# Start-up norm with separate square buffers and pair sums shared by two engines, an earlier hand-over of the first modulation quarter to the tensor engine, and value splits kept in the free weight slots

A Trainium2 kernel in raw Bass, reviewed for correctness before it was run.

## The reference

~~~python
import jax, jax.numpy as jnp
from jax import lax
import numpy as np
D_MODEL = 1024
BATCH = 1
SEQ = 512
DEPTH = 1
D_MIX = D_MODEL
CONV_CH = D_MIX // 2
CONV_GROUPS = 8
CONV_K = 3
ATT_HEADS = 8
ATT_W = D_MIX - CONV_CH
HEAD_DIM = ATT_W // ATT_HEADS
Q_BLOCK = 128
PROJ_COLS = 3 * CONV_CH + 3 * ATT_W + ATT_HEADS
PEER_HEADS = 8
N_KEYS = 128
N_EXPERTS = N_KEYS * N_KEYS
PEER_TOPK = 16
D_KEY = 256
TOKEN_CHUNK = 128
EPS = 1e-6
kernel_name = "hymba_conv_fox_peer_adaln_block"
def rms_norm(x, g):
    xf = x.astype(jnp.float32)
    y = xf * lax.rsqrt(jnp.mean(xf * xf, axis=-1, keepdims=True) + EPS)
    return (y * g.astype(jnp.float32)).astype(x.dtype)
def modulate(h, shift, scale):
    return h * (1 + scale[:, None, :]) + shift[:, None, :]
def short_gated_conv(conv_b, conv_c, conv_h, conv_w):
    z = conv_c * conv_h
    kern = conv_w.reshape(CONV_K, 1, CONV_CH)
    zc = lax.conv_general_dilated(z, kern, window_strides=(1,), padding=[(CONV_K - 1, 0)],
                                  dimension_numbers=('NWC', 'WIO', 'NWC'),
                                  feature_group_count=CONV_CH)
    return conv_b * zc
def forgetting_attention(q, k, v, log_f):
    _, S_, _, hd = q.shape
    Ft = jnp.cumsum(log_f, axis=1).transpose(0, 2, 1)
    scale = hd ** -0.5
    outs = []
    for i in range(S_ // Q_BLOCK):
        st = i * Q_BLOCK
        en = st + Q_BLOCK
        logits = jnp.einsum('bqhd,bkhd->bhqk', q[:, st:en], k[:, :en]) * scale
        bias = Ft[:, :, st:en, None] - Ft[:, :, None, :en]
        mask = jnp.arange(en)[None, :] <= jnp.arange(st, en)[:, None]
        logits = jnp.where(mask, logits + bias, -jnp.inf)
        p = jax.nn.softmax(logits, axis=-1)
        outs.append(jnp.einsum('bhqk,bkhd->bqhd', p, v[:, :en]))
    return jnp.concatenate(outs, axis=1)
def peer_ffn(h, w_q, sk1, sk2, eu, ev):
    B_, S_, D = h.shape
    q = (h @ w_q).astype(jnp.float32).reshape(B_, S_, PEER_HEADS, 2, D_KEY // 2)
    s1 = jnp.einsum('bshd,nd->bshn', q[..., 0, :], sk1.astype(jnp.float32))
    s2 = jnp.einsum('bshd,nd->bshn', q[..., 1, :], sk2.astype(jnp.float32))
    v1, i1 = lax.top_k(s1, PEER_TOPK)
    v2, i2 = lax.top_k(s2, PEER_TOPK)
    cand_s = (v1[..., :, None] + v2[..., None, :]).reshape(B_, S_, PEER_HEADS, PEER_TOPK * PEER_TOPK)
    cand_i = (i1[..., :, None] * N_KEYS + i2[..., None, :]).reshape(B_, S_, PEER_HEADS, PEER_TOPK * PEER_TOPK)
    top_s, pos = lax.top_k(cand_s, PEER_TOPK)
    eidx = jnp.take_along_axis(cand_i, pos, axis=-1)
    g = jax.nn.softmax(top_s, axis=-1)
    n_chunks = (B_ * S_) // TOKEN_CHUNK
    hc = h.reshape(n_chunks, TOKEN_CHUNK, D)
    ic = eidx.reshape(n_chunks, TOKEN_CHUNK, PEER_HEADS * PEER_TOPK)
    gc = g.reshape(n_chunks, TOKEN_CHUNK, PEER_HEADS * PEER_TOPK)
    def chunk(args):
        ht, it, gt = args
        u = eu[it]
        a = jax.nn.gelu(jnp.einsum('ckd,cd->ck', u, ht).astype(jnp.float32), approximate=False) * gt
        return jnp.einsum('ck,ckd->cd', a.astype(ht.dtype), ev[it])
    out = lax.map(chunk, (hc, ic, gc))
    return out.reshape(B_, S_, D)
def setup_inputs(seed: int = 0) -> dict:
    key = jax.random.key(seed)
    ks = jax.random.split(key, 17)
    nrm = jax.random.normal
    f32 = jnp.float32
    return {
        "x": nrm(ks[0], (BATCH, SEQ, D_MODEL), f32),
        "c": nrm(ks[1], (BATCH, D_MODEL), f32),
        "w_ada": nrm(ks[2], (DEPTH, D_MODEL, 6 * D_MODEL), f32) * (0.5 * D_MODEL ** -0.5),
        "b_ada": 0.01 * nrm(ks[3], (DEPTH, 6 * D_MODEL), f32),
        "norm1_g": 1.0 + 0.02 * nrm(ks[4], (DEPTH, D_MODEL), f32),
        "w_in": nrm(ks[5], (DEPTH, D_MODEL, PROJ_COLS), f32) * D_MODEL ** -0.5,
        "b_fgate": jax.random.uniform(ks[6], (DEPTH, ATT_HEADS), f32, 1.0, 4.0),
        "conv_w": nrm(ks[7], (DEPTH, CONV_K, CONV_CH), f32) * CONV_K ** -0.5,
        "q_norm_g": 1.0 + 0.02 * nrm(ks[8], (DEPTH, HEAD_DIM), f32),
        "k_norm_g": 1.0 + 0.02 * nrm(ks[9], (DEPTH, HEAD_DIM), f32),
        "w_out": nrm(ks[10], (DEPTH, D_MIX, D_MODEL), f32) * D_MIX ** -0.5,
        "norm2_g": 1.0 + 0.02 * nrm(ks[11], (DEPTH, D_MODEL), f32),
        "w_peer_q": nrm(ks[12], (DEPTH, D_MODEL, PEER_HEADS * D_KEY), f32) * D_MODEL ** -0.5,
        "sub_keys_1": nrm(ks[13], (DEPTH, N_KEYS, D_KEY // 2), f32) * (D_KEY // 2) ** -0.5,
        "sub_keys_2": nrm(ks[14], (DEPTH, N_KEYS, D_KEY // 2), f32) * (D_KEY // 2) ** -0.5,
        "expert_u": nrm(ks[15], (DEPTH, N_EXPERTS, D_MODEL), f32) * D_MODEL ** -0.5,
        "expert_v": nrm(ks[16], (DEPTH, N_EXPERTS, D_MODEL), f32) * 0.5,
    }
def reference(x, c, w_ada, b_ada, norm1_g, w_in, b_fgate, conv_w, q_norm_g, k_norm_g,
              w_out, norm2_g, w_peer_q, sub_keys_1, sub_keys_2, expert_u, expert_v):
    B_, S_, _ = x.shape
    cuts = [CONV_CH, 2 * CONV_CH, 3 * CONV_CH, 3 * CONV_CH + ATT_W,
            3 * CONV_CH + 2 * ATT_W, 3 * CONV_CH + 3 * ATT_W]
    for l in range(DEPTH):
        mod = jax.nn.silu(c) @ w_ada[l] + b_ada[l]
        sh1, sc1, g1, sh2, sc2, g2 = jnp.split(mod, 6, axis=-1)
        h = modulate(rms_norm(x, norm1_g[l]), sh1, sc1)
        p = h @ w_in[l]
        cb, cc, ch, q, k, v, fg = jnp.split(p, cuts, axis=-1)
        y_conv = short_gated_conv(cb, cc, ch, conv_w[l])
        q = rms_norm(q.reshape(B_, S_, ATT_HEADS, HEAD_DIM), q_norm_g[l]).astype(jnp.float32)
        k = rms_norm(k.reshape(B_, S_, ATT_HEADS, HEAD_DIM), k_norm_g[l]).astype(jnp.float32)
        v = v.reshape(B_, S_, ATT_HEADS, HEAD_DIM).astype(jnp.float32)
        log_f = jax.nn.log_sigmoid((fg + b_fgate[l]).astype(jnp.float32))
        y_att = forgetting_attention(q, k, v, log_f).reshape(B_, S_, ATT_W).astype(x.dtype)
        y = jnp.concatenate([y_conv, y_att], axis=-1) @ w_out[l]
        x = x + g1[:, None, :] * y
        h2 = modulate(rms_norm(x, norm2_g[l]), sh2, sc2)
        y2 = peer_ffn(h2, w_peer_q[l], sub_keys_1[l], sub_keys_2[l], expert_u[l], expert_v[l])
        x = x + g2[:, None, :] * y2
    return x
_drawn_inputs = setup_inputs
def setup_inputs(seed=0):
    import zlib
    import numpy as np
    out = dict(_drawn_inputs(seed))
    spreads = {}
    factors = {'b_ada': 3.659,
     'norm1_g': 4.715,
     'q_norm_g': 64.0,
     'k_norm_g': 64.0,
     'norm2_g': 39.632,
     'b_fgate': 16.799}
    for name, (base, spread) in spreads.items():
        noise = np.random.default_rng([zlib.crc32(name.encode()), seed]).standard_normal(out[name].shape)
        drawn = base * np.exp(spread * noise) if base else spread * noise
        out[name] = __import__('jax').numpy.asarray(drawn.astype(out[name].dtype))
    for name, factor in factors.items():
        out[name] = (out[name] * factor).astype(out[name].dtype)
    return out
~~~

## The kernel before

This version passed the check below.

Parts that the change does not touch are left out, as marked.

~~~python
from contextlib import ExitStack
import concourse.bass as bass
from concourse import mybir
F32 = mybir.dt.float32
F32R = mybir.dt.float32r
BF16 = mybir.dt.bfloat16
U32 = mybir.dt.uint32
ALU = mybir.AluOpType
ACT = mybir.ActivationFunctionType
AX = mybir.AxisListType
P = 128
D = 1024
T = 512
DK = D // P
TT = T // P
HEADS = 8
HD = 64
CT = 4
TOPK = 16
NK = 128
PH = 8
EPS = 1e-6
LOWEST = -3.0e38
MASKED = -1.0e30
RING = 4
LINE = 1024
AREA = 107 * 1024 + 256
C_V, C_Q, C_CONV, C_OUT, C_PEER, C_U, C_E = 0, 4, 12, 24, 32, 48, 176
ADA = 48
LATE_PARTS = (2, 4, 5, 3)
HEAD_TILES = (0, 3, 3, 2, 3, 3, 2, 3)
OUT_TILES = (2, 2, 2, 2, 2, 2, 1, 0)
ADA_RING = 2
ADA_LATE = len(LATE_PARTS) * DK
QUARTERS = 4
QW = D // QUARTERS
ADA_SUMMED = (6, 7, 7, 7)
SCALED_FIRST = 2
SQ_RING = 4
TOK_GROUP = 8
TOK_BLOCK = 32
GROUP = 4
HALF = T // 2
PAIR = TT // 2
ROWS = 8
SPLIT = D // 2
COEFS = 4
COEF_RING = 8
BEHIND = 5
AHEAD = 2
DENSE_ORDER = (4, 5, 6, 7, 0, 1, 2, 3)
TURNED_ORDER = (0, 1, 3, 2)
POOL_LO = 2
PAIRED = 2
U_A2, U_T, U_B, U_C = 31, 33, 36, 100
BODY_CHUNKS = 16
BODY_GROUPS = 8
GROUPS = HALF // TOK_GROUP
BLOCKS = HALF // TOK_BLOCK
TAKE_GROUPS = 8
SCORE_RING = 3
DECAY_RING = 4
SM_C, SM_BADA, SM_G1, SM_G2, SM_CW, SM_GQ, SM_GK, SM_BF = 0, 8, 56, 64, 72, 84, 85, 86
SM_N = SM_BF + 1
def build(nc, x_t, small, w_fg, sub_keys, w_ada, w_front, out_t):
    gelu_dram = nc.dram_tensor("gelu_spill", (PAIR, P, NK // RING, RING * P), F32).ap()
    decay_dram = nc.dram_tensor("decay_rows", (HEADS, T), F32).ap()
    gate_dram = nc.dram_tensor("gate_spill", (NK // GROUP, P, BLOCKS, GROUP * TOK_BLOCK), F32).ap()
    with ExitStack() as ctx:
        def sb(name, shape, dt):
            return ctx.enter_context(nc.sbuf_tensor(name, shape, dt))
        def sem(name):
            return ctx.enter_context(nc.semaphore(name))
# ... lines 74 to 116 left out
        kn = at("kn", 40, [P, CT, T], F32)
        vt = at("vt", 48, [P, TT, T], F32)
        probs = [[at(f"probs{b}_{q}", 56 + 5 * b + q * (q + 1) / 4, [P, (q + 1) * P], F32) for q in range(TT)]
                 for b in range(2)]
        probs_t = [at(f"probs_t{k}", 66 + (0, 2, 3.5, 4.5)[k], [P, T - k * P], F32) for k in range(TT)]
        decay = at("decay", 71, [P, DECAY_RING, T], F32)
        zbuf = at("zbuf", 79, [P, T + 2], F32)
        neg_f = at("neg_f", 68, [HEADS, T], F32)
        sq = at("sq", 85.25, [P, 2, T], F32)
        sq4 = at("sq4", 85.25, [P, SQ_RING, T], F32)
        std = at("std", 91.25, [P, 2, T], F32)
        rstd = at("rstd", 95.25, [P, T], F32)
        scaled = [at(f"scaled{k}", (74, 76, 81.25, 83.25, 85.25, 87.25, 97.25, 99.25)[k], [P, T], F32) for k in range(DK)]
        hfull = at("hfull", 101.25, [P, 2, T], F32)
        sq2 = at("sq2", 56, [P, 2, T], F32)
        sqsum = at("sqsum", 60, [P, T], F32)
        diag = at("diag", 62, [P, TT, P], F32)
        hraw2 = at("hraw2", 70, [P, 2, T], F32)
        ada2 = at("ada2", 83.25, [P, ADA_RING, D], F32)
# ... lines 136 to 157 left out
        esum = at("esum", 101.5, [P, 2, TT * PH], F32)
        gout = at("gout", 0, [P, RING, HALF], F32)
        same_key = at("same_key", 18, [P, 2, TOK_GROUP, NK], BF16)
        onehot = at("onehot", 38, [P, 2, TOK_GROUP, 3 * NK], F32R)
        gblock = at("gblock", 62, [P, 2, NK * TOK_BLOCK], F32)
        values_in = at("values_in", 62, [P, RING, D], F32)
        gates = at("gates", 78, [P, 2, BLOCKS, GROUP * TOK_BLOCK], F32)
        gelus = [gout[:, 2 * t:2 * t + 2, :].rearrange("p s n -> p (s n)") for t in range(PAIR)]
        prod = at("prod", 4, [P, RING, HALF], F32)
        value = at("value", 22, [P, PAIRED, D - SPLIT], F32)
        value_hi = at("value_hi", 26, [P, PAIRED, SPLIT], F32R)
        value_lo = at("value_lo", 14, [P, PAIRED, SPLIT], F32R)
        phi = at("phi", 18, [P, PAIRED, HALF], F32R)
        plo = at("plo", 20, [P, PAIRED, HALF], F32R)
        rows = [at(f"rows{m}", 30 + 4 * m, [P, D], F32) for m in range(ROWS)]
        dense = at("dense", 30, [P, PAIR, D], F32)
        acc = at("acc", 86, [P, PAIR, D], F32)
        coef = at("coef", 94, [P, PAIR, P], F32)
        gate_of = at("gate_of", 95, [P, PAIR, P], F32)
        expert = at("expert", 102, [P, 3, HALF], F32)
        row_at = at("row_at", 105, [P, HALF], U32)
# ... lines 179 to 183 left out
        ps = ctx.enter_context(nc.psum_tensor("ps", [P, 8, 512], F32))
# ... lines 185 to 188 left out
        norm_sums = ps[:, 2, 0:TT]
        squares_so_far = ps[:, 3, :]
        ada_late_so_far = ps[:, 4:6, :].rearrange("p b n -> p (b n)")
        def ada_so_far(q):
            return ps[:, 4 + q % 2, :]
        def ada_pair(q, j):
            return ada1[:, q * DK // 2 + j, :].rearrange("p (k s c) -> p k s c", k=2, s=2)
        def ada_tile(q, k):
            return ada1[:, q * DK // 2 + k // 2, k % 2 * 2 * QW:(k % 2 + 1) * 2 * QW]
        BANK = D // 2
        sums = [ps[:, 4:6, :].rearrange("p b n -> p (b n)"), ps[:, 7, :]]
        u_again = ps[:, 6, 0:HALF]
        def dense_sums(t, half):
            return ps[:, 2 * t + half, :]
        def dense_turned(pair):
            return ps[:, 2 * (pair % 2) + pair // 2, :]
        raw_loaded = [sem(f"raw_loaded{s}") for s in range(RING)]
        hi_ready = sem("hi_ready")
        lo_ready = sem("lo_ready")
# ... lines 208 to 215 left out
        ada1_in = [sem(f"ada1_in{k}") for k in range(2 * DK)]
        ada1_summed = sem("ada1_summed")
        ada1_done = sem("ada1_done")
        ada2_in = [sem(f"ada2_in{k}") for k in range(ADA_RING)]
        ada2_used = sem("ada2_used")
        adasum_done = sem("adasum_done")
        mod_ready = sem("mod_ready")
        sq_ready = sem("sq_ready")
        sq_paired = sem("sq_paired")
        sq_summed = sem("sq_summed")
        sq_added = sem("sq_added")
        ss_ready = sem("ss_ready")
        eps_ready = sem("eps_ready")
        std_ready = sem("std_ready")
        diag_ready = sem("diag_ready")
        rstd_ready = sem("rstd_ready")
        rstd_first_ready = sem("rstd_first_ready")
        scaled_ready = sem("scaled_ready")
        scaled_pool_ready = sem("scaled_pool_ready")
# ... lines 235 to 313 left out
        QK_BANKS = (0, 1, 2, 7)
# ... lines 315 to 343 left out
        def _(sp):
            def load(c, slot, lo_before):
                if lo_before is not None:
                    sp.wait_ge(lo_ready, lo_before)
                sp.dma_start(raw[:, slot, :], w_front[c]).then_inc(raw_loaded[slot], 16)
            def load_slab(g, j, slot, lo_before):
                sp.wait_ge(lo_ready, lo_before)
                some = w_front[bass.ds(g * RING + C_U, RING), :, 2 * j * P:2 * (j + 1) * P]
                sp.dma_start(raw[:, slot, :].rearrange("p (c n) -> p c n", c=RING), some.rearrange("c p n -> p c n"))\
                  .then_inc(raw_loaded[slot], 16)
            def load_again(e, s):
                if isinstance(e, int) and e < POOL_LO + RING:
                    sp.wait_ge(lo_ready, C_E + e - RING + 1)
                else:
                    sp.wait_ge(u_lo_ready, e - (POOL_LO + RING - 1))
                sp.dma_start(raw[:, s % RING, :], w_front[C_U + e]).then_inc(raw_loaded[s % RING], 16)
            def values_load(e, s):
                if not isinstance(e, int) or e >= RING:
                    sp.wait_ge(values_ready, e - (RING - 1))
                    sp.wait_ge(value_lo_ready, e - (RING - 1))
                sp.dma_start(values_in[:, s % RING, :], w_front[C_E + e]).then_inc(values_loaded[s % RING], 16)
            def load_front(c):
                load(c, c % RING, c - RING + 1 if c >= RING else None)
            sp.dma_start(sm[:, :], small).then_inc(small_in, 16)
            for half in range(2):
                some = slice(half * DK // 2, (half + 1) * DK // 2)
                sp.dma_start(xt[:, some, :], x_t[:, some, :]).then_inc(x_in[half], 16)
            def ada_rows(k, part):
                return w_ada[k * P:(k + 1) * P, part * D:(part + 1) * D]
            for q in range(QUARTERS):
                for j in range(DK // 2):
                    for part in range(2):
                        first = part * D + q * QW
                        some = w_ada[2 * j * P:(2 * j + 2) * P, first:first + QW].rearrange("(k p) c -> p k c", k=2)
                        sp.dma_start(ada_pair(q, j)[:, :, part, :], some).then_inc(ada1_in[q * DK // 2 + j], 16)
                load_front(q)
            for c in range(RING, 2 * RING - 1):
# ... lines 381 to 455 left out
            def v_step(e, s, chunk=True, values=True, group=None):
# ... lines 457 to 460 left out
                if group is not None:
                    sp.wait_ge(prod_ready, e + 1)
                    gate_load(group, s // GROUP % 2)
            def group_after(e):
# ... lines 465 to 467 left out
            for n, j in enumerate(DENSE_ORDER):
                sp.wait_ge(out_ready, DK + n + 1)
                sp.dma_start(out_t[j * P:(j + 1) * P, :], xt[:, j, :]).then_inc(stored, 16)
            sp.wait_ge(stored, 16 * DK)
        @block.gpsimd
        def _(pool):
            g = nc.gpsimd
            g.memset(ones[:, :], 1.0).then_inc(consts, 1)
            g.memset(ident[:, :], 0.0).then_inc(consts, 1)
            g.memset(identb[:, :], 0.0).then_inc(consts, 1)
# ... lines 478 to 480 left out
            g.iota(iota_key[:, :], [[1, NK]], base=0, channel_multiplier=0,
                   allow_small_or_imprecise_dtypes=True).then_inc(consts, 1)
            g.iota(iota_slot[:, :], [[1, TOPK]], base=0, channel_multiplier=0,
                   allow_small_or_imprecise_dtypes=True).then_inc(consts, 1)
            pool.wait_ge(consts, 8)
            g.affine_select(out=ident[:, :], in_=ident[:, :], compare_op=ALU.not_equal, fill=1.0, base=0,
                            pattern=[[-1, P]], channel_multiplier=1).then_inc(consts, 1)
# ... lines 488 to 491 left out
            for b in range(P // HD):
                part = slice(b * HD, (b + 1) * HD)
                pool.wait_ge(consts, 11 + b)
                g.memset(head_ones[part, part], 1.0).then_inc(consts, 1)
            def lo_part(c, s):
                pool.wait_ge(hi_ready, c + 1)
                g.tensor_tensor(wlo[:, s, :], raw[:, s, :], whi[:, s, :].bitcast(F32), ALU.subtract)\
                 .then_inc(lo_ready, 1)
            pool.wait_ge(consts, 13)
            g.iota(token[:, :], [[P, PAIR]], base=0, channel_multiplier=1,
                   allow_small_or_imprecise_dtypes=True).then_inc(token_ready, 1)
            pool.wait_ge(token_ready, 1)
            for c in range(RING):
                lo_part(c, c)
                if c == 0:
                    pool.wait_ge(rstd_first_ready, 1)
                for k in range(2 * c + SCALED_FIRST, min(2 * c + SCALED_FIRST + 2, DK)):
                    g.tensor_tensor(scaled[k][:, :], xt[:, k, :], rstd[:, :], ALU.mult).then_inc(scaled_pool_ready, 1)
                for k in (2 * c, 2 * c + 1):
                    pool.wait_ge(hfull_ready, k + 1)
                    g.tensor_tensor(alo[:, k, :], hfull[:, k % 2, :], ahi[:, k, :].bitcast(F32), ALU.subtract)\
                     .then_inc(alo_first_ready, 1)
            for c in range(RING, 2 * RING):
                lo_part(c, c % RING)
            pool.wait_ge(ada1_done, QUARTERS)
            pool.wait_ge(hfull_ready, DK)
            pool.wait_ge(lo_ready, 2 * RING)
            for h in range(HEADS):
                other = slice((1 - h % 2) * HD, (2 - h % 2) * HD)
                if h >= 1:
                    pool.wait_ge(zeros_ready, h)
                g.memset(q_of[h][other, :], 0.0).then_inc(zeros_ready, 1)
            pool.wait_ge(zeros_ready, HEADS)
            with pool.Fori(2, C_E // RING) as i:
                for s in range(RING):
                    lo_part(i * RING + s, s)
            def fetch_row(m):
                n, t, slot = m // PAIR, m % PAIR, m % ROWS
                if m >= ROWS:
                    pool.wait_ge(row_added, m - ROWS + 1)
                g.indirect_dma_start(rows[slot][:, :], None, w_front.rearrange("c p n -> (c p) n"),
                                     bass.IndirectOffsetOnAxis(row_at[:, t * P + n:t * P + n + 1], 0))\
                 .then_inc(row_in[slot], 16)
            def fetch_coef(m):
                n, t = m // PAIR, m % PAIR
# ... lines 537 to 540 left out
            for e in range(POOL_LO):
                lo_part(C_E + e, e)
            pool.wait_ge(places_ready, 1)
            for m in range(ROWS):
                fetch_row(m)
            for t in range(PAIR):
                pool.wait_ge(gelu_stored[t], 16 * (NK // RING + 1))
            ahead = 4 * COEFS
            for m in range(ahead):
# ... lines 550 to 556 left out
        def _(act):
            a = nc.scalar
            def split(c, slot, loads, used):
                act.wait_ge(raw_loaded[slot], 16 * loads)
                if used is not None:
                    act.wait_ge(chunk_used, used)
                a.activation(whi[:, slot, :], raw[:, slot, :], ACT.Copy).then_inc(hi_ready, 1)
            def split_front(c):
                split(c, c % RING, c // RING + 1, c - RING + 1 if c >= RING else None)
# ... lines 566 to 572 left out
            a.activation(silu[:, 0, :], sm[:, SM_C:SM_C + DK], ACT.Exp, scale=-1.0).then_inc(exp_c, 1)
            def square(out, k):
                a.activation(out, xt[:, k, :], ACT.Square).then_inc(sq_ready, 1)
            def norm_root(n, out, sums):
                act.wait_ge(ss_ready, n + 1)
                a.activation(out, sums, ACT.Sqrt, bias=eps[:, :], scale=1.0 / D).then_inc(std_ready, 1)
            def modulated_hi(k, part):
# ... lines 580 to 588 left out
                a.activation(ahi[:, k, :], scaled[k][:, :], ACT.Identity, bias=shift, scale=scale).then_inc(ahi_ready, 1)
                if k >= 2:
                    act.wait_ge(alo_first_ready, k - 1)
                a.activation(hfull[:, k % 2, :], scaled[k][:, :], ACT.Identity, bias=shift, scale=scale).then_inc(hfull_ready, 1)
            act.wait_ge(eps_ready, 1)
            a.activation(root_scratch[:, :], eps[:, :], ACT.Sqrt)
            for k in range(DK):
                if k % (DK // 2) == 0:
                    act.wait_ge(x_in[k // (DK // 2)], 16)
                if k >= SQ_RING and k % 2 == 0:
                    act.wait_ge(sq_summed, (k - SQ_RING) // 2 + 1)
                square(sq4[:, k % SQ_RING, :], k)
            norm_root(0, std[:, 1, :], ps[:, 6, :])
            for k in range(DK):
                if k % 2 == 0:
                    split_front(k // 2)
                first_hi(k)
            act.wait_ge(wfg_in, 16)
            a.activation(wfg_hi[:, :], wfg[:, :], ACT.Copy).then_inc(wfg_hi_ready, 1)
            act.wait_ge(consts, 13)
            a.activation(head_ones_r[:, :], head_ones[:, :], ACT.Copy).then_inc(head_ones_ready, 1)
            for c in range(C_V + 1, C_Q):
                split_front(c + 3)
            act.wait_ge(chunk_used, C_Q)
            for t in range(TT):
                a.activation(vt[:, t, :], ps[:, t, :], ACT.Copy).then_inc(v_taken, 1)
            act.wait_ge(fg_neg, 1)
            a.activation(fz[:, 3, :], fz[:, 2, :], ACT.Exp).then_inc(fg_ln, 1)
# ... lines 617 to 624 left out
            for i in range(2 * CT):
# ... lines 626 to 632 left out
                act.wait_ge(qsq_ready, i + 1)
                a.activation(qsq_hi[:, i % 2, :], sq[:, i % 2, :], ACT.Copy).then_inc(qsq_hi_ready, 1)
                if i >= 1:
                    head_root(i - 1)
            def conv_part(n):
                act.wait_ge(chunk_used, C_CONV + n + 1)
                i = n // 3
                if n % 3 == 0:
                    if i >= 1:
                        act.wait_ge(z_ready, i)
                    a.activation(cgate[:, :], ps[:, conv_bank(n), :], ACT.Copy).then_inc(cgate_ready, 1)
                elif n % 3 == 2:
                    act.wait_ge(yconv_ready, i + 1)
# ... lines 646 to 713 left out
            def weights_exp(pair):
                act.wait_ge(topk_done, pair + 1)
                some = slice(pair * HALF, (pair + 1) * HALF)
                a.activation(picked[:, 2, some], picked[:, 2, some], ACT.Exp).then_inc(gate_exp, 1)
            for e in range(U_A2 // RING * RING, U_B):
                u_step(e, e // RING, e % RING)
                if e == U_A2:
                    weights_exp(0)
                if e == U_T + 1:
                    act.wait_ge(slots_done, 1)
                    a.activation(gate_hi[:, :], ps[:, 2, 0:HALF], ACT.Copy).then_inc(gate_hi_ready, 1)
            def take_scatter(g, s):
                for half in range(2):
                    act.wait_ge(scat_done, g * 2 + (half + 5))
                    a.activation(group_gates(s, half), group_sums(0, half), ACT.Copy).then_inc(scat_hi_taken, 1)
            for i in range((U_C - U_B) // BODY_CHUNKS):
                for m in range(BODY_CHUNKS):
# ... lines 731 to 738 left out
            def again_split(e, q, s):
                act.wait_ge(raw_loaded[s], 16 * (q + (C_E // RING + 1)))
                if isinstance(e, int) and e < PAIRED:
                    act.wait_ge(chunk_used, C_E + e - RING + 1)
                else:
                    act.wait_ge(chunk_used, e + (C_E - PAIRED + 1))
                a.activation(whi[:, s % PAIRED, :], raw[:, s, :], ACT.Copy).then_inc(hi_ready, 1)
            def value_take(e, q, s):
                act.wait_ge(values_loaded[s], 16 * (q + 1))
                if not isinstance(e, int) or e >= PAIRED:
                    act.wait_ge(values_used, e - (PAIRED - 1))
                a.activation(value_hi[:, s % PAIRED, :], values_in[:, s, 0:SPLIT], ACT.Copy).then_inc(value_hi_ready, 1)
                a.activation(value[:, s % PAIRED, :], values_in[:, s, SPLIT:D], ACT.Copy).then_inc(values_ready, 1)
            def prod_hi(e, s):
                act.wait_ge(prod_ready, e + 1)
                a.activation(phi[:, s % PAIRED, :], prod[:, s % PAIRED, :], ACT.Copy).then_inc(phi_ready, 1)
            def v_step(e, q, s, chunk=True, take=True):
                act.wait_ge(chunk_used, e + (C_E + 1))
                if not isinstance(e, int) or e >= RING:
                    act.wait_ge(prod_ready, e - (RING - 1))
                else:
                    act.wait_ge(gelu_stored[s // 2], 16 * (NK // RING + 1))
# ... lines 761 to 779 left out
            for half in (1, 0):
                act.wait_ge(dense_done, 2 - half)
                a.activation(dense[:, 0, half * SPLIT:(half + 1) * SPLIT], dense_sums(0, half), ACT.Copy)\
                 .then_inc(dense_taken[0], 1)
        @block.vector
        def _(dve):
# ... lines 786 to 795 left out
            def add_square(k):
                dve.wait_ge(sq_ready, DK + k + 1)
                if k == 0:
                    v.tensor_copy(squares_so_far, sq2[:, 0, :]).then_inc(sq_added, 1)
                else:
                    dve.drain()
                    v.tensor_tensor(sqsum[:, :] if k == DK - 2 else squares_so_far, squares_so_far, sq2[:, k % 2, :],
                                    ALU.add).then_inc(sq_added, 1)
            def token_reciprocals():
                dve.wait_ge(std_ready, 2)
# ... lines 806 to 817 left out
            def make_alo(k, part):
                dve.wait_ge(ahi_ready, DK + k + 1)
                v.scalar_tensor_tensor(alo[:, k, :], hraw2[:, k % 2, :], sh(part, k),
                                       ahi[:, k, :].bitcast(F32),
                                       ALU.add, ALU.subtract).then_inc(alo_ready, 1)
            def modulated(part):
                for k in range(DK + 1):
# ... lines 825 to 828 left out
            def ada_term(total, k, tile, ready, so_far):
                if k == 0:
                    v.tensor_scalar(total, tile, silu[:, 0, 0:1], None, ALU.mult).then_inc(ready, 1)
                else:
                    v.scalar_tensor_tensor(total, tile, silu[:, 0, k:k + 1], so_far, ALU.mult, ALU.add).then_inc(ready, 1)
            def take_mod(n, done, bank=7):
                first = LATE_PARTS[n] * DK
                dve.wait_ge(adasum_done, done)
                v.tensor_tensor(mod[:, first:first + DK], ps[:, bank, first:first + DK],
                                sm[:, SM_BADA + first:SM_BADA + first + DK], ALU.add).then_inc(mod_ready, 1)
            def pair_squares(i):
                dve.wait_ge(sq_ready, 2 * i + 2)
                first, second = (sq4[:, (2 * i + n) % SQ_RING, :] for n in range(2))
                v.tensor_tensor(first, first, second, ALU.add).then_inc(sq_paired, 1)
            def first_ada(q, k):
                if k % 2 == 0:
                    dve.wait_ge(ada1_in[q * DK // 2 + k // 2], 32)
                dve.drain()
                factor = silu[:, 0, k:k + 1]
                if k == 0:
                    v.tensor_scalar(ada_so_far(q), ada_tile(q, k), factor, None, ALU.mult)
                elif k < ADA_SUMMED[q] - 1:
# ... lines 851 to 854 left out
            def first_mod(q):
                def columns(x):
                    return x.rearrange("p (s k) -> p s k", s=2)[:, :, 2 * q:2 * q + 2]
                dve.wait_ge(ada1_done, q + 1)
                v.tensor_tensor(columns(mod[:, 0:2 * DK]), columns(ps[:, 7, 0:2 * DK]),
                                columns(sm[:, SM_BADA:SM_BADA + 2 * DK]), ALU.add).then_inc(mod_ready, 1)
                dve.drain()
                k0 = 2 * q
                v.scalar_tensor_tensor(gs[:, 0, k0:k0 + 2], mod[:, DK + k0:DK + k0 + 2], 1.0,
                                       sm[:, SM_G1 + k0:SM_G1 + k0 + 2], ALU.add, ALU.mult).then_inc(gs_ready, 1)
            pair_squares(0)
            pair_squares(1)
            for k in range(ADA_SUMMED[0]):
                first_ada(0, k)
                if k in (1, 3):
                    pair_squares(2 + k // 2)
            dve.wait_ge(std_ready, 1)
            v.reciprocal(rstds[0], std[:, 1, :]).then_inc(rstd_first_ready, 1)
            first_mod(0)
            for k in range(SCALED_FIRST):
                v.tensor_tensor(scaled[k][:, :], xt[:, k, :], rstds[0], ALU.mult).then_inc(scaled_ready, 1)
            for q in range(1, QUARTERS):
                for k in range(ADA_SUMMED[q]):
                    first_ada(q, k)
                first_mod(q)
            dve.wait_ge(wfg_hi_ready, 1)
            v.tensor_tensor(wfg_lo[:, :], wfg[:, :], wfg_hi[:, :].bitcast(F32), ALU.subtract).then_inc(wfg_lo_ready, 1)
            dve.wait_ge(fg_done, 1)
            v.tensor_scalar(fz[:, 0, :], ps[0:HEADS, 5, :], sm[0:HEADS, SM_BF:SM_BF + 1], None, ALU.add)
# ... lines 884 to 1146 left out
            def make_prod(e):
# ... lines 1148 to 1151 left out
                if e >= PAIRED:
                    dve.wait_ge(values_used, e - PAIRED + 1)
                v.tensor_tensor(prod[:, e % PAIRED, :].rearrange("p (b t) -> p b t", t=TOK_BLOCK),
                                gout[:, e % RING, :].rearrange("p (b t) -> p b t", t=TOK_BLOCK),
                                gates[:, g % 2, :, s * TOK_BLOCK:(s + 1) * TOK_BLOCK], ALU.mult).then_inc(prod_ready, 1)
            def again_lo(e):
                dve.wait_ge(hi_ready, C_E + e + 1)
                v.tensor_tensor(wlo[:, e % PAIRED, :], raw[:, e % RING, :], whi[:, e % PAIRED, :].bitcast(F32),
                                ALU.subtract).then_inc(u_lo_ready, 1)
            def scale_coefs(b):
                dve.wait_ge(coef_in[b % COEF_RING], 16 * PAIR * COEFS * (b // COEF_RING + 1))
# ... lines 1163 to 1176 left out
                        if n == 0:
                            last = v.tensor_scalar(total, row[:, some], factor, None, ALU.mult)
                        else:
                            last = v.scalar_tensor_tensor(total, row[:, some], factor, so_far, ALU.mult, ALU.add)
                    last.then_inc(row_added, 1)
            def rows_done(e):
                return min(NK, max(0, e - BEHIND) * NK // (NK - BEHIND - AHEAD))
            def make_value_lo(e):
                dve.wait_ge(value_hi_ready, e + 1)
                v.tensor_tensor(value_lo[:, e % PAIRED, :], values_in[:, e % RING, 0:SPLIT],
                                value_hi[:, e % PAIRED, :].bitcast(F32), ALU.subtract).then_inc(value_lo_ready, 1)
            def prod_lo(e):
                dve.wait_ge(phi_ready, e + 1)
                v.tensor_tensor(plo[:, e % PAIRED, :], prod[:, e % PAIRED, :], phi[:, e % PAIRED, :].bitcast(F32),
                                ALU.subtract).then_inc(plo_ready, 1)
            make_value_lo(0)
            for e in range(NK):
                make_prod(e)
                if e + PAIRED < NK:
                    again_lo(e + PAIRED)
# ... lines 1197 to 1207 left out
            def add_out(j, f):
                bank = ps[:, 4 + j // 2, :] if f == 1 else dense_turned(j // 2)
                total = bank[:, j % 2 * HALF:(j % 2 + 1) * HALF]
                x_j = xt[:, j, f * HALF:(f + 1) * HALF]
                v.scalar_tensor_tensor(x_j, total, sh(5, j), x_j, ALU.mult, ALU.add).then_inc(out_ready, 1)
            for n, pair in enumerate(TURNED_ORDER):
                dve.wait_ge(turned, n + 1)
                for j in (2 * pair, 2 * pair + 1):
                    add_out(j, 1)
            for n, j in enumerate(DENSE_ORDER):
                if n % 4 == 0:
                    dve.wait_ge(dense_done, n // 4 + 1)
                    half = 1 - n // 4
                    v.tensor_copy(dense[:, 1, half * SPLIT:(half + 1) * SPLIT], dense_sums(1, half)).then_inc(dense_taken[1], 1)
                dve.wait_ge(out_done, n // 2 + 1)
                add_out(j, 0)
        @block.tensor
        def _(pe):
            mm = nc.tensor.matmul
            pe.sem_inc(scat_done, 4)
            def column(k):
                return slice(k * P, (k + 1) * P)
            def product(out, pairs):
# ... lines 1231 to 1241 left out
            def project_as_ready(chunks, outs, hi, lo, waits):
                for n, (k, hi_wait, lo_wait) in enumerate(waits):
                    def lo_product(c, out):
                        last = mm(out, weights(c % RING, k)[0], lo[:, k, :], start=False, stop=n == DK - 1)
                        if n == DK - 1:
                            last.then_inc(chunk_used, 1)
                    pe.wait_ge(*(lo_wait if n else hi_wait))
                    for c, out in zip(chunks, outs):
                        if n == 0:
# ... lines 1251 to 1256 left out
                    if n == 0:
                        pe.wait_ge(*lo_wait)
                        for c, out in zip(chunks, outs):
                            lo_product(c, out)
            def modulation(total, first, bank=7):
                for k in range(total.shape[-1] // P):
                    n = first + k
# ... lines 1264 to 1279 left out
                        mm(out(part, m), block(ada_tile(q, k), part, m), silu[:, 0, k:k + 1],
                           start=k == ADA_SUMMED[q] and (part, m) == (0, 0), stop=False, skip_group_check=True)
                pe.wait_ge(ada1_summed, q + 1)
                for part, m in columns:
                    last = mm(out(part, m), block(adasum1[:, q, :], part, m), ones[:, 0:1], start=False, stop=True,
                              skip_group_check=True)
                last.then_inc(ada1_done, 1)
            pe.wait_ge(consts, 13)
            for i in range(DK // 2):
                pe.wait_ge(sq_paired, i + 1)
                last = mm(ps[:, 6, :], ones[:, :], sq4[:, 2 * i % SQ_RING, :], start=i == 0, stop=i == DK // 2 - 1)
                last.then_inc(sq_summed, 1)
            pe.wait_ge(sq_summed, DK // 2)
            pe.sem_inc(ss_ready, 1)
            first_modulation(0)
            def value_products(k, acts, weight, final=False):
                c, half = C_V + k // 2, k % 2
                for t in range(TT):
                    last = mm(ps[:, t, :], acts[:, k, column(t)], weight[:, c % RING, half * T:(half + 1) * T],
                              start=k == 0 and acts is ahi and weight is whi, stop=final)
                return last
            for c in range(C_V, C_Q):
                first, second = 2 * (c - C_V), 2 * (c - C_V) + 1
                pe.wait_ge(hi_ready, c + 1)
                pe.wait_ge(ahi_ready, first + 1)
                value_products(first, ahi, whi)
                pe.wait_ge(lo_ready, c + 1)
                value_products(first, ahi, wlo)
                pe.wait_ge(ahi_ready, second + 1)
                value_products(second, ahi, whi)
                if c < C_Q - 1:
                    first_modulation(c - C_V + 1)
                value_products(second, ahi, wlo)
                pe.wait_ge(*lo_parts(0, first))
                value_products(first, alo, whi)
                pe.wait_ge(*lo_parts(0, second))
                value_products(second, alo, whi, final=second == DK - 1).then_inc(chunk_used, 1)
            pe.wait_ge(wfg_lo_ready, 1)
            product(ps[:, 5, :], [((wfg_hi[:, column(k)], wfg_lo[:, column(k)]), (ahi[:, k, :], alo[:, k, :]))
                                  for k in range(DK)]).then_inc(fg_done, 1)
            def head_squares(i):
                pe.wait_ge(qsq_lo_ready, i + 1)
                out = ps[:, 3 + i % 2, :]
                mm(out, head_ones_r[:, :], qsq_hi[:, i % 2, :], start=True, stop=False)
                mm(out, head_ones_r[:, :], qsq_lo[:, i % 2, :], start=False, stop=True).then_inc(qss_ready, 1)
            for i in range(2 * CT):
                if i < 3:
# ... lines 1327 to 1468 left out
            pe.wait_ge(slots_taken, 3)
            with pe.Fori(0, (U_C - U_B) // BODY_CHUNKS) as i:
                for m in range(BODY_CHUNKS):
                    u_slab(i * BODY_CHUNKS + (U_B + m), m)
                    for j in groups_after(m):
                        scatter(i * BODY_GROUPS + j, j)
            with pe.Fori(U_C // RING, NK // RING) as i:
                for s in range(RING):
                    u_slab(i * RING + s, s)
            def v_tile(e, s, final=False):
                pe.wait_ge(prod_ready, e + 1)
                pe.wait_ge(values_ready, e + 1)
                slot = s % PAIRED
                vh, vl = value_hi[:, slot, :], value_lo[:, slot, :]
                for t in range(PAIR):
                    last = mm(dense_sums(t, 1), prod[:, slot, column(t)], value[:, slot, :],
                              start=False, stop=final, skip_group_check=True)
                if final:
                    last.then_inc(dense_done, 1)
                pe.wait_ge(plo_ready, e + 1)
                pe.wait_ge(value_lo_ready, e + 1)
                for t in range(PAIR):
                    out = dense_sums(t, 0)
                    mm(out, phi[:, slot, column(t)], vh, start=False, stop=False, skip_group_check=True)
                    mm(out, phi[:, slot, column(t)], vl, start=False, stop=False, skip_group_check=True)
                    last = mm(out, plo[:, slot, column(t)], vh, start=False, stop=final, skip_group_check=True)
                last.then_inc(dense_done if final else values_used, 1)
            def again(e, s):
                if not isinstance(e, int) or e > 0:
                    pe.wait_ge(gelu_done, e + (NK + 2))
                else:
                    pe.wait_ge(gelu_done, NK + 1)
                if not isinstance(e, int) or e >= POOL_LO:
                    pe.wait_ge(u_lo_ready, e - (POOL_LO - 1))
                else:
                    pe.wait_ge(lo_ready, e + (C_E + 1))
# ... lines 1505 to 1537 left out
def kernel(x, c, w_ada, b_ada, norm1_g, w_in, b_fgate, conv_w, q_norm_g, k_norm_g,
# ... lines 1539 to 1556 left out
    small = np.concatenate([
        features(c[0]), features(b_ada[0]), features(norm1_g[0]), features(norm2_g[0]),
        conv_w[0].reshape(3, CT, P).transpose(2, 1, 0).reshape(P, 3 * CT),
        np.tile(q_norm_g[0], P // HD)[:, None], np.tile(k_norm_g[0], P // HD)[:, None],
# ... lines 1561 to 1571 left out
    aps = [nc.dram_tensor(n, a.shape, F32, kind="ExternalInput").ap() for n, a in arrays.items()]
    out_t = nc.dram_tensor("out_t", (D, T), F32, kind="ExternalOutput").ap()
# ... lines 1574 to 1577 left out
~~~

## The change

The start-up path is shortened. Every squared feature tile gets its own buffer, so the scalar engine never waits for the matmuls while it squares, and the pair sums are divided between the vector engine and GpSimd. The vector engine sums only four tiles of the first modulation quarter and the tensor engine takes the rest, followed by one more fp32 product that keeps the array occupied before the value projection. In the expert-value phase every second chunk is split into hi and lo parts over its full width, and the parts of all chunks are held in slots 2 and 3 of `whi` and `wlo`, so the plain fp32 products and the scalar copies into `value` are halved.

~~~diff
--- before.py
+++ after.py
@@ -33,11 +33,11 @@
 ADA_RING = 2
 ADA_LATE = len(LATE_PARTS) * DK
 QUARTERS = 4
 QW = D // QUARTERS
-ADA_SUMMED = (6, 7, 7, 7)
+ADA_SUMMED = (4, 7, 7, 7)
 SCALED_FIRST = 2
-SQ_RING = 4
+PAIRS_ON_DVE = 2
 TOK_GROUP = 8
 TOK_BLOCK = 32
 GROUP = 4
 HALF = T // 2
@@ -122,9 +122,9 @@
         decay = at("decay", 71, [P, DECAY_RING, T], F32)
         zbuf = at("zbuf", 79, [P, T + 2], F32)
         neg_f = at("neg_f", 68, [HEADS, T], F32)
         sq = at("sq", 85.25, [P, 2, T], F32)
-        sq4 = at("sq4", 85.25, [P, SQ_RING, T], F32)
+        squares = [at(f"square{k}", (85.25, 87.25, 89.25, 91.25, 97.25, 99.25, 101.25, 103.25)[k], [P, T], F32) for k in range(DK)]
         std = at("std", 91.25, [P, 2, T], F32)
         rstd = at("rstd", 95.25, [P, T], F32)
         scaled = [at(f"scaled{k}", (74, 76, 81.25, 83.25, 85.25, 87.25, 97.25, 99.25)[k], [P, T], F32) for k in range(DK)]
         hfull = at("hfull", 101.25, [P, 2, T], F32)
@@ -163,11 +163,10 @@
         values_in = at("values_in", 62, [P, RING, D], F32)
         gates = at("gates", 78, [P, 2, BLOCKS, GROUP * TOK_BLOCK], F32)
         gelus = [gout[:, 2 * t:2 * t + 2, :].rearrange("p s n -> p (s n)") for t in range(PAIR)]
         prod = at("prod", 4, [P, RING, HALF], F32)
-        value = at("value", 22, [P, PAIRED, D - SPLIT], F32)
-        value_hi = at("value_hi", 26, [P, PAIRED, SPLIT], F32R)
-        value_lo = at("value_lo", 14, [P, PAIRED, SPLIT], F32R)
+        value = at("value", 22, [P, D - SPLIT], F32)
+        value_hi, value_lo = (w[:, PAIRED:2 * PAIRED, :] for w in (whi, wlo))
         phi = at("phi", 18, [P, PAIRED, HALF], F32R)
         plo = at("plo", 20, [P, PAIRED, HALF], F32R)
         rows = [at(f"rows{m}", 30 + 4 * m, [P, D], F32) for m in range(ROWS)]
         dense = at("dense", 30, [P, PAIR, D], F32)
@@ -194,8 +193,14 @@
         def ada_pair(q, j):
             return ada1[:, q * DK // 2 + j, :].rearrange("p (k s c) -> p k s c", k=2, s=2)
         def ada_tile(q, k):
             return ada1[:, q * DK // 2 + k // 2, k % 2 * 2 * QW:(k % 2 + 1) * 2 * QW]
+        def whole(e):
+            return e % PAIRED == 0
+        def split_width(e):
+            return D if whole(e) else SPLIT
+        def halves_left(e):
+            return sum(not whole(k) for k in range(e + 1))
         BANK = D // 2
         sums = [ps[:, 4:6, :].rearrange("p b n -> p (b n)"), ps[:, 7, :]]
         u_again = ps[:, 6, 0:HALF]
         def dense_sums(t, half):
@@ -221,9 +226,9 @@
         adasum_done = sem("adasum_done")
         mod_ready = sem("mod_ready")
         sq_ready = sem("sq_ready")
         sq_paired = sem("sq_paired")
-        sq_summed = sem("sq_summed")
+        sq_paired_pool = sem("sq_paired_pool")
         sq_added = sem("sq_added")
         ss_ready = sem("ss_ready")
         eps_ready = sem("eps_ready")
         std_ready = sem("std_ready")
@@ -358,9 +363,10 @@
                     sp.wait_ge(u_lo_ready, e - (POOL_LO + RING - 1))
                 sp.dma_start(raw[:, s % RING, :], w_front[C_U + e]).then_inc(raw_loaded[s % RING], 16)
             def values_load(e, s):
                 if not isinstance(e, int) or e >= RING:
-                    sp.wait_ge(values_ready, e - (RING - 1))
+                    if not whole(e - RING):
+                        sp.wait_ge(values_ready, halves_left(e - RING))
                     sp.wait_ge(value_lo_ready, e - (RING - 1))
                 sp.dma_start(values_in[:, s % RING, :], w_front[C_E + e]).then_inc(values_loaded[s % RING], 16)
             def load_front(c):
                 load(c, c % RING, c - RING + 1 if c >= RING else None)
@@ -500,8 +506,12 @@
             pool.wait_ge(consts, 13)
             g.iota(token[:, :], [[P, PAIR]], base=0, channel_multiplier=1,
                    allow_small_or_imprecise_dtypes=True).then_inc(token_ready, 1)
             pool.wait_ge(token_ready, 1)
+            for i in range(PAIRS_ON_DVE, DK // 2):
+                pool.wait_ge(sq_ready, 2 * i + 2)
+                first, second = (squares[2 * i + n][:, :] for n in range(2))
+                g.tensor_tensor(first, first, second, ALU.add).then_inc(sq_paired_pool, 1)
             for c in range(RING):
                 lo_part(c, c)
                 if c == 0:
                     pool.wait_ge(rstd_first_ready, 1)
@@ -594,11 +604,9 @@
             a.activation(root_scratch[:, :], eps[:, :], ACT.Sqrt)
             for k in range(DK):
                 if k % (DK // 2) == 0:
                     act.wait_ge(x_in[k // (DK // 2)], 16)
-                if k >= SQ_RING and k % 2 == 0:
-                    act.wait_ge(sq_summed, (k - SQ_RING) // 2 + 1)
-                square(sq4[:, k % SQ_RING, :], k)
+                square(squares[k][:, :], k)
             norm_root(0, std[:, 1, :], ps[:, 6, :])
             for k in range(DK):
                 if k % 2 == 0:
                     split_front(k // 2)
@@ -746,10 +754,12 @@
             def value_take(e, q, s):
                 act.wait_ge(values_loaded[s], 16 * (q + 1))
                 if not isinstance(e, int) or e >= PAIRED:
                     act.wait_ge(values_used, e - (PAIRED - 1))
-                a.activation(value_hi[:, s % PAIRED, :], values_in[:, s, 0:SPLIT], ACT.Copy).then_inc(value_hi_ready, 1)
-                a.activation(value[:, s % PAIRED, :], values_in[:, s, SPLIT:D], ACT.Copy).then_inc(values_ready, 1)
+                width = split_width(e)
+                a.activation(value_hi[:, s % PAIRED, 0:width], values_in[:, s, 0:width], ACT.Copy).then_inc(value_hi_ready, 1)
+                if not whole(e):
+                    a.activation(value[:, :], values_in[:, s, SPLIT:D], ACT.Copy).then_inc(values_ready, 1)
             def prod_hi(e, s):
                 act.wait_ge(prod_ready, e + 1)
                 a.activation(phi[:, s % PAIRED, :], prod[:, s % PAIRED, :], ACT.Copy).then_inc(phi_ready, 1)
             def v_step(e, q, s, chunk=True, take=True):
@@ -837,9 +847,9 @@
                 v.tensor_tensor(mod[:, first:first + DK], ps[:, bank, first:first + DK],
                                 sm[:, SM_BADA + first:SM_BADA + first + DK], ALU.add).then_inc(mod_ready, 1)
             def pair_squares(i):
                 dve.wait_ge(sq_ready, 2 * i + 2)
-                first, second = (sq4[:, (2 * i + n) % SQ_RING, :] for n in range(2))
+                first, second = (squares[2 * i + n][:, :] for n in range(2))
                 v.tensor_tensor(first, first, second, ALU.add).then_inc(sq_paired, 1)
             def first_ada(q, k):
                 if k % 2 == 0:
                     dve.wait_ge(ada1_in[q * DK // 2 + k // 2], 32)
@@ -861,14 +871,12 @@
                 dve.drain()
                 k0 = 2 * q
                 v.scalar_tensor_tensor(gs[:, 0, k0:k0 + 2], mod[:, DK + k0:DK + k0 + 2], 1.0,
                                        sm[:, SM_G1 + k0:SM_G1 + k0 + 2], ALU.add, ALU.mult).then_inc(gs_ready, 1)
-            pair_squares(0)
-            pair_squares(1)
+            for i in range(PAIRS_ON_DVE):
+                pair_squares(i)
             for k in range(ADA_SUMMED[0]):
                 first_ada(0, k)
-                if k in (1, 3):
-                    pair_squares(2 + k // 2)
             dve.wait_ge(std_ready, 1)
             v.reciprocal(rstds[0], std[:, 1, :]).then_inc(rstd_first_ready, 1)
             first_mod(0)
             for k in range(SCALED_FIRST):
@@ -1182,10 +1190,11 @@
             def rows_done(e):
                 return min(NK, max(0, e - BEHIND) * NK // (NK - BEHIND - AHEAD))
             def make_value_lo(e):
                 dve.wait_ge(value_hi_ready, e + 1)
-                v.tensor_tensor(value_lo[:, e % PAIRED, :], values_in[:, e % RING, 0:SPLIT],
-                                value_hi[:, e % PAIRED, :].bitcast(F32), ALU.subtract).then_inc(value_lo_ready, 1)
+                width = split_width(e)
+                v.tensor_tensor(value_lo[:, e % PAIRED, 0:width], values_in[:, e % RING, 0:width],
+                                value_hi[:, e % PAIRED, 0:width].bitcast(F32), ALU.subtract).then_inc(value_lo_ready, 1)
             def prod_lo(e):
                 dve.wait_ge(phi_ready, e + 1)
                 v.tensor_tensor(plo[:, e % PAIRED, :], prod[:, e % PAIRED, :], phi[:, e % PAIRED, :].bitcast(F32),
                                 ALU.subtract).then_inc(plo_ready, 1)
@@ -1285,14 +1294,16 @@
                               skip_group_check=True)
                 last.then_inc(ada1_done, 1)
             pe.wait_ge(consts, 13)
             for i in range(DK // 2):
-                pe.wait_ge(sq_paired, i + 1)
-                last = mm(ps[:, 6, :], ones[:, :], sq4[:, 2 * i % SQ_RING, :], start=i == 0, stop=i == DK // 2 - 1)
-                last.then_inc(sq_summed, 1)
-            pe.wait_ge(sq_summed, DK // 2)
-            pe.sem_inc(ss_ready, 1)
+                if i < PAIRS_ON_DVE:
+                    pe.wait_ge(sq_paired, i + 1)
+                else:
+                    pe.wait_ge(sq_paired_pool, i - PAIRS_ON_DVE + 1)
+                last = mm(ps[:, 6, :], ones[:, :], squares[2 * i][:, :], start=i == 0, stop=i == DK // 2 - 1)
+            last.then_inc(ss_ready, 1)
             first_modulation(0)
+            mm(ps[:, 5, :], ones[:, :], xt[:, 0, :], start=True, stop=True)
             def value_products(k, acts, weight, final=False):
                 c, half = C_V + k // 2, k % 2
                 for t in range(TT):
                     last = mm(ps[:, t, :], acts[:, k, column(t)], weight[:, c % RING, half * T:(half + 1) * T],
@@ -1474,26 +1485,35 @@
                         scatter(i * BODY_GROUPS + j, j)
             with pe.Fori(U_C // RING, NK // RING) as i:
                 for s in range(RING):
                     u_slab(i * RING + s, s)
-            def v_tile(e, s, final=False):
-                pe.wait_ge(prod_ready, e + 1)
-                pe.wait_ge(values_ready, e + 1)
-                slot = s % PAIRED
-                vh, vl = value_hi[:, slot, :], value_lo[:, slot, :]
+            def split_products(e, half, final):
+                slot = e % PAIRED
+                some = slice(half * SPLIT, (half + 1) * SPLIT)
+                vh, vl = value_hi[:, slot, some], value_lo[:, slot, some]
+                pe.wait_ge(phi_ready, e + 1)
+                pe.wait_ge(value_hi_ready, e + 1)
                 for t in range(PAIR):
-                    last = mm(dense_sums(t, 1), prod[:, slot, column(t)], value[:, slot, :],
-                              start=False, stop=final, skip_group_check=True)
-                if final:
-                    last.then_inc(dense_done, 1)
-                pe.wait_ge(plo_ready, e + 1)
+                    mm(dense_sums(t, half), phi[:, slot, column(t)], vh, start=False, stop=False, skip_group_check=True)
                 pe.wait_ge(value_lo_ready, e + 1)
                 for t in range(PAIR):
-                    out = dense_sums(t, 0)
-                    mm(out, phi[:, slot, column(t)], vh, start=False, stop=False, skip_group_check=True)
-                    mm(out, phi[:, slot, column(t)], vl, start=False, stop=False, skip_group_check=True)
-                    last = mm(out, plo[:, slot, column(t)], vh, start=False, stop=final, skip_group_check=True)
-                last.then_inc(dense_done if final else values_used, 1)
+                    mm(dense_sums(t, half), phi[:, slot, column(t)], vl, start=False, stop=False, skip_group_check=True)
+                pe.wait_ge(plo_ready, e + 1)
+                for t in range(PAIR):
+                    last = mm(dense_sums(t, half), plo[:, slot, column(t)], vh, start=False, stop=final, skip_group_check=True)
+                return last
+            def v_tile(e, s, final=False):
+                if whole(e):
+                    split_products(e, 1, final)
+                else:
+                    pe.wait_ge(prod_ready, e + 1)
+                    pe.wait_ge(values_ready, halves_left(e))
+                    for t in range(PAIR):
+                        last = mm(dense_sums(t, 1), prod[:, e % PAIRED, column(t)], value[:, :],
+                                  start=False, stop=final, skip_group_check=True)
+                    if final:
+                        last.then_inc(dense_done, 1)
+                split_products(e, 0, final).then_inc(dense_done if final else values_used, 1)
             def again(e, s):
                 if not isinstance(e, int) or e > 0:
                     pe.wait_ge(gelu_done, e + (NK + 2))
                 else:
~~~

## The check

The check is the build for the chip, then a run in the instruction-level simulator with its race detector on. The run must end, and the outputs must be finite and agree with the reference within bounds. The ways it can end:

A. it passes
B. a data race: two accesses to the same memory (SBUF, PSUM or DRAM) that nothing orders, a PSUM bank conflict among them
C. a semaphore race: a wait that different increments can meet, or an increment or clear that is not ordered with a wait and can change what the wait sees
D. deadlock or hang: instructions wait on each other for ever, whether the build finds the cycle, the simulator stops, or the run times out
E. NaN or inf turns up in an output or on the way
F. wrong values: finite, but they differ from the reference by more than the check allows
G. a read of memory that was never written or still holds another tile's data, or an access out of bounds
H. the build refuses the kernel: no space, an operand or instruction that the hardware rules do not allow, or a check of the builder such as low-precision accumulation
I. the chip stops the program with an error

## The review, before the run

**PSUM bank 5 at start-up (least trusted).** The change adds `mm(ps[:, 5, :], ones[:, :], xt[:, 0, :], start=True, stop=True)` after `first_modulation(0)`. It carries no increment and has no wait of its own.

Bank 5 is not idle at that point. `ada_so_far(q)` returns `ps[:, 4 + q % 2, :]`, so for q = 1 the vector engine's running sum is exactly `ps[:, 5, :]`. `first_ada(1, 0)` writes it with `v.tensor_scalar(ada_so_far(q), ...)`, and later steps read and rewrite it.

The vector engine waits for the following before that write:
- `first_mod(0)` waits for `ada1_done >= 1`. That increment sits on the last matmul of `first_modulation(0)`, one instruction before the new product.
- The two `scaled` products wait for nothing further.
- `first_ada(1, 0)` waits for `ada1_in[4]`, which a load raises.

None of these covers the new matmul. In the other direction, the tensor engine does not wait for the vector engine between its `ada1_done` increment and this product. The two writes of the same 128 × 512 words are therefore unordered.

Timing may separate them: about two 512-wide fp32 vector operations stand between, against one fp32 512-column matmul. That is not an ordering. The Trainium skill's PSUM page asks for a semaphore between engines that touch one bank and quadrant. The later `ada1_summed` wait in `first_modulation(1)` comes after the product, so it does not help.

**Square buffers.** The eight 2 KiB tiles occupy 85.25–93.25 and 97.25–105.25. `std[:, 1, :]` is 93.25–95.25 and `rstd` is 95.25–97.25, so neither is hit. Tiles 0, 1, 4 and 5 lie under `scaled[4]` to `scaled[7]`, and tiles 6 and 7 lie under `hfull`. Those are written only after `rstd_first_ready`, which follows `std_ready`, `ss_ready` and the last sum matmul. Safe among the visible buffers.

**Pair sums.** The vector engine waits for `sq_ready` 2 and 4, GpSimd for 6 and 8. The tensor engine waits for `sq_paired` 1, 2 and `sq_paired_pool` 1, 2. The scalar engine raises all eight squares before `norm_root`, and GpSimd's pair sums precede its wait on `hi_ready`, so there is no cycle. `last.then_inc(ss_ready, 1)` still raises it once.

**`ADA_SUMMED[0] = 4`.** The vector engine sums k = 0..3 and the tensor engine takes 4..7. Tiles 4 and 5 belong to load j = 2, where formerly only j = 3 was read raw. The waits in the omitted lines of `first_modulation` must cover `ada1_in[2]`. This is probable but not visible.

**Value phase counts.** `values_ready` now rises only for odd e, and `halves_left(e)` counts exactly those. The single `value` buffer is rewritten at odd e after `values_used >= e - 1`, so tile e − 2 is finished. `values_load` for an even predecessor relies on `value_lo_ready`, which follows `value_hi_ready`, so both readers are done. The final e = 127 is odd, so `dense_done` still rises twice.

**Slots 2 and 3 of `whi`/`wlo`.** `again_split` and `again_lo` use slots 0 and 1 only, so the steady state is disjoint. `value_take(0)` and `value_take(1)` overwrite the slots of chunks 174 and 175 and need `chunk_used` 175 and 176. `value_take` has no such wait for e < 2, so it depends on an earlier scalar wait in omitted lines. This is a second, weaker doubt.

**Symbolic indices.** `whole(e)` and `range(e + 1)` need integer e. The vector loop is `for e in range(NK)`, and the few lines of the load driver suggest a Python loop there too. The `isinstance` guards look left over.

**Numerics.** The three split products match those already used for the other half. The sum `phi·vh + phi·vl + plo·vh` drops only the lo·lo term.

Chances: A 5%, B 84%, C 1%, D 2%, E 1%, F 2%, G 1%, H 4%, I 0%.

Forecast: B

## The result

The version failed with a data race.

~~~text
PsumBankConflict: PSUM bank conflict (core 0): DVE WRITE(ps) and the earlier PE WRITE(ps) both use PSUM bank 5, partitions 0-31, and nothing orders them: the earlier instruction is PE instruction #25 and engine DVE is only synchronized with PE instructions through #24. Two engines may not access one 2048-byte PSUM bank within the same 32-partition quadrant at the same time, reads included and whether or not their bytes overlap (here partitions 0-127 on PE and 0-127 on DVE): the bank is one single-ported RAM per partition and the hardware does not arbitrate. On trn2 the NEFF runs to completion and NRT reports TRAINIUM_NC_ERROR_TYPE_PSUM_COLLISION (NRT_EXEC_COMPLETED_WITH_ERR, code 1004), a colliding read can return corrupted data and a colliding Activation or DVE write is mostly dropped; measured for every pairing of a PE write, an Activation read or write and a DVE read or write in one block, clean across quadrants and across banks. Order the two with a semaphore wait, or put them on different banks. (neuron-cc's scheduler fences such pairs, in a pass concourse does not run; Tile serializes the accesses to each PSUM bank.)
Prior Instruction I-9730 :  PE Matmult out=[dt.float32@ps_set+2560:[[4096, 128], [1, 512]]] in=[dt.float32@xt_set:[[4096, 128], [1, 512]], dt.float32@ones_set:[[128, 128], [1, 128]]] start_tensor_calc=True stop_tensor_calc=True tile_size=(128, 128) tile_position=(0, 0) 
Current Instruction I-6135 : DVE TensorScalarPtr out=[dt.float32@ps_set+2560:[[4096, 128], [1, 512]]] in=[dt.float32@ada1_49_set+4096:[[16384, 128], [1, 512]], dt.float32@silu_set:[[24, 128], [1, 1]]] op0=AluOpType.mult reverse0=False op1=AluOpType.bypass reverse1=False apply_transpose=False is_tensor_scalar_addr=False is_scalar_tensor_tensor=False is_tensor_tensor_scan=False negate_second_output=False 
~~~

## The repair

A later version passed the same check. Against the failing version:

~~~diff
--- before.py
+++ after.py
@@ -1296,19 +1296,19 @@
             pe.wait_ge(consts, 13)
             for i in range(DK // 2):
                 if i < PAIRS_ON_DVE:
                     pe.wait_ge(sq_paired, i + 1)
                 else:
                     pe.wait_ge(sq_paired_pool, i - PAIRS_ON_DVE + 1)
                 last = mm(ps[:, 6, :], ones[:, :], squares[2 * i][:, :], start=i == 0, stop=i == DK // 2 - 1)
             last.then_inc(ss_ready, 1)
             first_modulation(0)
-            mm(ps[:, 5, :], ones[:, :], xt[:, 0, :], start=True, stop=True)
+            mm(ps[:, TT - 1, :], ones[:, :], xt[:, 0, :], start=True, stop=True)
             def value_products(k, acts, weight, final=False):
                 c, half = C_V + k // 2, k % 2
                 for t in range(TT):
                     last = mm(ps[:, t, :], acts[:, k, column(t)], weight[:, c % RING, half * T:(half + 1) * T],
                               start=k == 0 and acts is ahi and weight is whi, stop=final)
                 return last
             for c in range(C_V, C_Q):
                 first, second = 2 * (c - C_V), 2 * (c - C_V) + 1
                 pe.wait_ge(hi_ready, c + 1)
~~~

## Why

**The fault.** The change adds one product to the tensor engine's start-up stream, right after `first_modulation(0)`:

`mm(ps[:, 5, :], ones[:, :], xt[:, 0, :], start=True, stop=True)`

Its result is read by nothing in the lines shown. Its destination is not free, however. The vector engine keeps the running modulation sum in `ada_so_far(q)`, which returns `ps[:, 4 + q % 2, :]`. For q = 0 that is bank 4, and for q = 1 it is bank 5.

**The two instructions in the message.**
- Both name `ps_set+2560`. With 512 words per bank, 2560 / 512 = 5, so both write all of bank 5 on 128 partitions.
- The earlier one reads `xt_set` and `ones_set`, which is the added product.
- The later one is a vector-engine multiply with input `ada1_49_set+4096` and factor `silu_set` at offset 0. A load slot of `ada1` is 1024 words wide, so 4096 is slot 4, that is `q * DK // 2` with q = 1. The factor is `silu[:, 0, 0:1]`, so k = 0. This is `first_ada(1, 0)`, through `v.tensor_scalar(ada_so_far(q), ada_tile(q, k), factor, None, ALU.mult)`.

**What orders them.** In code order the tensor engine issues the last matmul of `first_modulation(0)` with `last.then_inc(ada1_done, 1)`, then the added product. The vector engine passes `dve.wait_ge(ada1_done, q + 1)` in `first_mod(0)`, does the two `scaled` products, and enters `first_ada(1, 0)`. Its only further wait there is on `ada1_in[4]`, raised by a load.

The semaphore therefore covers the matmul before the added product and not the product itself. That is the report's "only synchronized with PE instructions through #24" against instruction #25.

The count fits if matmuls alone are counted, from 1. There are 4 matmuls for the square sums, 4 tiles (k = 4..7) times 4 columns = 16 products, and 4 closing ones: 24 in all. The figure of 4 columns is taken from what `first_mod` reads, since part of `first_modulation` is left out.

Nothing orders the pair the other way either. No tensor-engine wait on the vector engine stands between that increment and the added product.

**The repair.** One line changes: `ps[:, 5, :]` becomes `ps[:, TT - 1, :]`, which is bank 3.
- The next writers of bank 3 are `value_products` on the tensor engine, in the same stream. Their first product has `start=k == 0 and acts is ahi and weight is whi`, so it replaces whatever the added product left.
- In the lines shown, the scalar engine first reads the bank after `act.wait_ge(chunk_used, C_Q)`, long after.
- In the lines shown, the vector engine first uses bank 3 through `squares_so_far`, in `add_square`. That function waits for `sq_ready` above `DK`, so it belongs to the second norm. Its reads of the bank through `dense_sums(1, 1)` and `dense_turned(3)` come at the end of the kernel.

The repair removes the shared bank, so it cures the race and does not merely hide it.

**What has nothing to do with it.** The repair leaves every other changed line alone, and that version passes. `ADA_SUMMED`, the separate `squares` buffers, the pair sums on GpSimd, the `ss_ready` increment, and the value phase with slots 2 and 3 of `whi` and `wlo` are not part of the failure.

**Not settled.** No run shows how far apart the two writes are in time. Keeping bank 5 but issuing the product before the matmul that raises `ada1_done` should also order the pair (not run).

## On a chip

Yes, if the two writes overlap: the Trainium skill's PSUM page says that two engines on one bank and quadrant raise `PSUM_COLLISION` and that the vector engine's write is then mostly dropped, which would spoil the second quarter of the first modulation. By the code, a product that lands after `first_ada(1, 0)` would also overwrite its sum, even without a same-cycle collision. How often the two meet on a chip is not shown.

## The review in hindsight

The review named the added product, its bank and the conflicting write. The deciding step was to expand `ps[:, 4 + q % 2, :]` at q = 1 and then ask which tensor-engine instruction `ada1_done` sits on: "That increment sits on the last matmul of `first_modulation(0)`, one instruction before the new product." The report says the same with #24 and #25.

It also declined to accept likely timing as an order. That timing remark is approximate: "about two 512-wide fp32 vector operations stand between" counts the wide operations correctly but leaves out `first_mod(0)`'s own two narrow vector instructions and its `dve.drain()`, which also come after the wait on `ada1_done`. This does not affect the conclusion.

Its weaker doubts were the waits for `ada1_in[2]`, the first use of slots 2 and 3 of `whi` and `wlo`, and integer indices in `whole(e)`. All three are left unchanged in the version that passes, so none of them failed the check.

## What to carry to other kernels

When an instruction is added only to keep an engine busy, treat its destination as a real write: list every alias of that PSUM bank, including ones computed from a loop index such as `4 + q % 2`. A semaphore raised by one instruction says nothing about the next instruction of the same engine, so an instruction placed after the increment is not covered by a wait that this increment meets. For a scratch bank, check that every earlier access by another engine is ordered before the write, that no accumulation group is open in the bank, and that the other engines wait for the completion of the write, or of a later starting matmul with which the same engine overwrites it, before they touch it.
